# A change to a kernel

A Trainium2 kernel in raw Bass. Each change is traced through the code before it is run; then its result is given, and at the end why.

## The inputs

From the reference program:

~~~python
D_MODEL = 1024
BATCH = 1
SEQ = 2048
DEPTH = 1
PLE_DIM = 256
HEAD_DIM = 64
DIFF_HEADS = 4
DIFF_QK = 2 * HEAD_DIM
DIFF_V = 2 * HEAD_DIM
DIFF_WIDTH = DIFF_HEADS * DIFF_V
DIL_HEADS = 8
DIL_WIDTH = DIL_HEADS * HEAD_DIM
DIL_PATTERNS = ((128, 1), (512, 4), (2048, 16))
MIX_WIDTH = DIFF_WIDTH + DIL_WIDTH
Q_BLOCK = 128
NORM_EPS = 1e-6
MASK_VALUE = -1e30
IN_SPLIT_SIZES = (
    DIFF_HEADS * DIFF_QK,
    DIFF_HEADS * DIFF_QK,
    DIFF_WIDTH,
    DIL_WIDTH,
    DIL_WIDTH,
    DIL_WIDTH,
    MIX_WIDTH,
)
IN_WIDTH = sum(IN_SPLIT_SIZES)
IN_SPLIT_IDX = tuple(int(v) for v in np.cumsum(IN_SPLIT_SIZES)[:-1])
N_MIXERS = 4
EPS = 1e-6
NEG = -1e30
BIG = 1e30
T5_BUCKETS = 32
T5_MAX_DIST = 128
ATTN_HEADS = 16
HEAD_DIM_2 = D_MODEL // ATTN_HEADS
KV_HEADS = 4
GQA = ATTN_HEADS // KV_HEADS
SWA_WINDOW = 128
RWKV_HEAD = 64
RWKV_HEADS = D_MODEL // RWKV_HEAD
RWKV_LORA_W = 64
RWKV_LORA_A = 64
RWKV_GN_EPS = 64e-5
NSA_CMP_LEN = 32
NSA_CMP_STRIDE = 16
LRU_C = 8.0
def setup_inputs(seed=0):
    out = dict(first_inputs(seed))
    for name, value in second_inputs(seed + 1).items():
        if name != "x":
            out[name + "_2"] = value
    return out
def setup_inputs(seed=0):
    import zlib
    import numpy as np
    out = dict(_drawn_inputs(seed))
    spreads = {}
    factors = {'mix_norm_g': 4.568,
     'diff_q_norm_g': 8.0,
     'diff_k_norm_g': 8.0,
     'lambda_q1': 7.343,
     'lambda_k2': 8.0,
     'diff_sub_norm_g': 8.0,
     'dil_q_norm_g': 8.0,
     'dil_k_norm_g': 8.0,
     'ple_norm_g': 200.0,
     'norm_g_2': 6.755,
     'a_sinks_2': 64.0}
    for name, (base, spread) in spreads.items():
        noise = np.random.default_rng([zlib.crc32(name.encode()), seed]).standard_normal(out[name].shape)
        drawn = base * np.exp(spread * noise) if base else spread * noise
        out[name] = __import__('jax').numpy.asarray(drawn.astype(out[name].dtype))
    for name, factor in factors.items():
        out[name] = (out[name] * factor).astype(out[name].dtype)
    return out
~~~

## The kernel

This version passes the check below. Parts that the changes do not touch are left out, as marked.

~~~python
import math
from contextlib import ExitStack
import numpy as np
import concourse.bass as bass
from concourse import mybir
ALU = mybir.AluOpType
ACT = mybir.ActivationFunctionType
F32 = mybir.dt.float32
F32R = mybir.dt.float32r
BF16 = mybir.dt.bfloat16
AX_X = mybir.AxisListType.X
P = 128
# ... lines 13 to 15 left out
NT = S // P
# ... lines 17 to 84 left out
class InOutputs:
# ... lines 86 to 91 left out
    def store(self, sp, kind, col, k, stage, arrived):
        if kind == "rows":
            sp.dma_start(self.rows_v[2 * col + k // 4][k % 4], stage.rearrange("p (t n) -> p t n", n=P)).then_inc(arrived, 16)
        elif kind == "silu_cols":
# ... lines 96 to 176 left out
def first_projection(nc, c, x, gain, w, outputs, next_loads, lasting, qk):
# ... lines 178 to 273 left out
    with Phase(nc, "p") as ph:
# ... lines 275 to 305 left out
        y_lo_made = ph.sem("y_lo_made")
# ... lines 307 to 353 left out
        def _(sp):
# ... lines 355 to 375 left out
            for n in range(PRODUCTS):
# ... lines 377 to 383 left out
                if n in x_loads_at:
                    sp.wait_ge(y_lo_made, 12)
                    sp.wait_ge(acc_full, 2 * n)
                    inputs.load_x(sp, x_loads_at[n])
                if g == PAIRS_IN_ALL - 1 and form < 4:
                    sp.wait_ge(acc_full, 2 * n)
                    if form == 0:
                        sp.wait_ge(y_lo_made, 22)
# ... lines 392 to 465 left out
        def _(act):
# ... lines 467 to 475 left out
            def square_rows(t):
# ... lines 477 to 479 left out
                if t >= FIRST_TILES:
# ... lines 481 to 484 left out
                    else:
                        act.wait_ge(y_lo_made, 12)
# ... lines 487 to 503 left out
            def make_y_hi(half, form):
                if half == 1:
                    act.wait_ge(acc_full, 2 * (first_of(len(IN_PAIRS) - 1) + form) + 2)
                elif form == 5:
                    act.wait_ge(acc_full, 2 * 6 + 2)
                if form in (0, 1):
                    act.wait_ge(raw_by_dve, FIRST_TILES + NT if half == 1 else 4)
                elif form == 3:
                    act.wait_ge(t1_made, 1 + half)
                elif form == 4:
                    act.wait_ge(raw_by_dve, FIRST_TILES + NT)
                else:
                    act.wait_ge((t3_made, t4_made)[form - 5], 4 * half + 4)
                act.activation(y_at(y_hi, form, ALL), y_raw(RAW_OF_FORM[form], ALL), ACT.Copy).then_inc(y_hi_made, 1)
            def keep_p1(g, j):
# ... lines 519 to 522 left out
                else:
                    act.wait_ge(y_lo_made, 10)
# ... lines 525 to 577 left out
            make_y_hi(0, 1)
# ... lines 579 to 603 left out
            make_y_hi(0, 3)
# ... lines 605 to 611 left out
            make_y_hi(0, 6)
            make_x_hi(9)
            make_y_hi(0, 5)
# ... lines 615 to 617 left out
            for n in range(PLAIN, PRODUCTS):
# ... lines 619 to 636 left out
                if kind_of(g, 1) == "silu_cols":
                    if form in (1, 4):
                        gate(n, 1)
                    elif form == 6:
# ... lines 641 to 648 left out
                elif n in split_at:
                    make_y_hi(1, split_at[n])
# ... lines 651 to 657 left out
        def _(dve):
# ... lines 659 to 662 left out
            def make_first_lo(half):
                dve.wait_ge(y_hi_made, half + 1)
                kts = slice(2 * half, 2 * half + 2)
                dve.tensor_tensor(y_at(y_lo, 0, ALL)[:, kts], y_raw(0, ALL)[:, kts],
                                  y_at(y_hi, 0, ALL)[:, kts].bitcast(F32), ALU.subtract).then_inc(y_lo_made, 1)
# ... lines 668 to 686 left out
            def sum_t2(half, n):
                dve.wait_ge(t1_made, 1 + half)
                dve.wait_ge(y_lo_made, (5, 14)[half] + n * half)
# ... lines 690 to 694 left out
            def make_t2_lo(half, n):
                dve.wait_ge(y_hi_made, (5, 14)[half] + n + 1)
                dve.tensor_tensor(y_at(y_lo, 2, n), t2_of(half, n), y_at(y_hi, 2, n).bitcast(F32), ALU.subtract)\
                   .then_inc(y_lo_made, 1)
            def make_y_lo(half, form):
                dve.wait_ge(y_hi_made, y_need[half][form])
                dve.tensor_tensor(y_at(y_lo, form, ALL), y_raw(RAW_OF_FORM[form], ALL),
                                  y_at(y_hi, form, ALL).bitcast(F32), ALU.subtract).then_inc(y_lo_made, 1)
            def make_plain_lo(slot):
                dve.wait_ge(y_hi_made, {5: 4, 4: 5}[slot])
                dve.tensor_tensor(y_at(y_lo, slot, ALL), y_raw(RAW_OF_PLAIN[slot], ALL),
                                  y_at(y_hi, slot, ALL).bitcast(F32), ALU.subtract).then_inc(y_lo_made, 1)
            def add_parts(n, j):
# ... lines 708 to 711 left out
                elif form < 6:
# ... lines 713 to 759 left out
            make_y_lo(0, 1)
# ... lines 761 to 772 left out
            make_y_lo(0, 3)
# ... lines 774 to 776 left out
            make_y_lo(0, 6)
            make_y_lo(0, 5)
            for n in range(PLAIN, PRODUCTS):
# ... lines 780 to 799 left out
                elif n in split_at:
                    make_y_lo(1, split_at[n])
# ... lines 802 to 804 left out
        def _(pe):
# ... lines 806 to 841 left out
            for n in range(PRODUCTS):
                g, form = pair_of(n), form_of(n)
                for j in range(2):
                    if j == 0:
                        pe.wait_ge(x_lo_made, n + 1)
                        if n > 0 and (n < PLAIN + FORMS or g == len(IN_PAIRS)):
                            pe.wait_ge(y_lo_made, y_wait(n))
# ... lines 849 to 851 left out
                    elif n < PLAIN + 2:
                        wait_plain((5, 7)[n - PLAIN], j)
                    elif form == 2:
# ... lines 855 to 857 left out
                    for kt in range(4):
                        if (kt, j) == sum_place(n) and norms_in(n):
                            sum_squares(norm_before(n))
                        if n == 0 and j == 0 and kt % 2 == 0:
                            pe.wait_ge(y_lo_made, kt // 2 + 1)
# ... lines 863 to 886 left out
def second_projection(nc, c, inputs, outputs, next_inputs, handed, lasting, sq_sums):
# ... lines 888 to 925 left out
    def wait_low_room(eng, g, i, j):
        before = QUAD_OUT * g + i
# ... lines 928 to 932 left out
        elif kind_of(last[0], j) == "rows":
# ... lines 934 to 942 left out
    with Phase(nc, "s") as ph:
# ... lines 944 to 965 left out
        y_lo_made = ph.sem("y_lo_made")
# ... lines 967 to 992 left out
        def _(sp):
# ... lines 994 to 1005 left out
            for n in range(PRODUCTS):
# ... lines 1007 to 1009 left out
                if n in tables_at:
                    sp.wait_ge(y_lo_made, y_need[1][6])
                    next_inputs.load_tables(sp, tables_at[n])
                if n in raw_at:
                    sp.wait_ge(y_lo_made, y_need[1][6])
# ... lines 1015 to 1025 left out
        def _(pool):
# ... lines 1027 to 1030 left out
            for n in range(PRODUCTS):
# ... lines 1032 to 1035 left out
                if n in x_loads_at:
                    pool.wait_ge(y_lo_made, y_need[0][6])
# ... lines 1038 to 1043 left out
        def _(act):
# ... lines 1045 to 1067 left out
            def make_y_hi(half, form):
                if half == 1:
                    act.wait_ge(acc_full, 2 * (SECOND - FORMS + form) + 2)
                if form in (0, 1) and half == 1:
                    act.wait_ge(raw_by_dve, NT - READY)
                elif form in (0, 1):
                    act.wait_ge(inputs.first_kept, 2 * READY)
                elif form == 3:
                    act.wait_ge(inputs.first_t1_made, 1)
                    act.wait_ge(t1_made, 1 + half)
                elif form == 4:
                    act.wait_ge(raw_by_dve, (NT - READY) * half + 1 - half)
                else:
                    act.wait_ge((t3_made, t4_made)[form - 5], 4 * half + 2)
                act.activation(y_at(y_hi, form, ALL), y_raw(RAW_OF_FORM[form], ALL), ACT.Copy).then_inc(y_hi_made, 1)
# ... lines 1083 to 1109 left out
            make_y_hi(0, 1)
# ... lines 1111 to 1117 left out
            make_y_hi(0, 3)
# ... lines 1119 to 1122 left out
            for n in range(2, PRODUCTS):
# ... lines 1124 to 1129 left out
                for j in range(2):
                    if form == 0:
                        keep_p1(g, j)
                    elif form in FINAL_OF_FORM:
                        finish(g, FINAL_OF_FORM[form], j)
                if 2 <= n <= 4:
                    make_y_hi(0, n + 2)
# ... lines 1137 to 1142 left out
                elif n in split_at:
                    make_y_hi(1, split_at[n])
        @block.vector
        def _(dve):
# ... lines 1147 to 1166 left out
            def make_first_lo(half):
                dve.wait_ge(y_hi_made, half + 1)
                kts = slice(2 * half, 2 * half + 2)
                dve.tensor_tensor(y_at(y_lo, 0, ALL)[:, kts], y_raw(0, ALL)[:, kts],
                                  y_at(y_hi, 0, ALL)[:, kts].bitcast(F32), ALU.subtract).then_inc(y_lo_made, 1)
# ... lines 1172 to 1179 left out
            def sum_t2(half, n):
# ... lines 1181 to 1185 left out
                else:
                    dve.wait_ge(t1_made, 2)
                    if n >= 2:
                        dve.wait_ge(y_lo_made, y_need[1][1] + n - 1)
                dve.tensor_tensor(t2_at(half, n), y_raw(3, part_of(half, n)), y_raw(2, part_of(half, n)), ALU.subtract)\
                   .then_inc(t2_made, 1)
            def sum_t3_t4(half, n):
                part = part_of(half, n)
                dve.wait_ge(t2_made, 2 * half + n + 1)
                dve.wait_ge(y_lo_made, y_need[half][1])
                dve.tensor_tensor(y_raw(0, part), t2_at(half, n), y_raw(0, part), ALU.subtract).then_inc(t3_made, 1)
                dve.tensor_tensor(y_raw(1, part), y_raw(1, part), t2_at(half, n), ALU.subtract).then_inc(t4_made, 1)
            def make_t2_lo(half, n):
                dve.wait_ge(y_hi_made, y_need[half][1] + n + 1)
                part = part_of(half, n)
                dve.tensor_tensor(y_at(y_lo, 2, part), t2_at(half, n), y_at(y_hi, 2, part).bitcast(F32), ALU.subtract)\
                   .then_inc(y_lo_made, 1)
            def make_y_lo(half, form):
                dve.wait_ge(y_hi_made, y_need[half][form])
                dve.tensor_tensor(y_at(y_lo, form, ALL), y_raw(RAW_OF_FORM[form], ALL),
                                  y_at(y_hi, form, ALL).bitcast(F32), ALU.subtract).then_inc(y_lo_made, 1)
            def add_parts(n, j):
# ... lines 1208 to 1211 left out
                elif form < 6:
# ... lines 1213 to 1236 left out
            make_y_lo(0, 1)
# ... lines 1238 to 1250 left out
            make_y_lo(0, 3)
# ... lines 1252 to 1256 left out
            for n in range(2, PRODUCTS):
# ... lines 1258 to 1266 left out
                if 2 <= n <= 4:
                    make_y_lo(0, n + 2)
# ... lines 1269 to 1287 left out
                elif n in split_at:
                    make_y_lo(1, split_at[n])
        @block.tensor
        def _(pe):
# ... lines 1292 to 1310 left out
            for n in range(PRODUCTS):
                g, form = n // FORMS, n % FORMS
                half = g // len(SWA_PAIRS)
                for j in range(2):
                    if j == 0:
                        pe.wait_ge(x_lo_made, n + 1)
                        if g % len(SWA_PAIRS) == 0 and n > 0:
                            pe.wait_ge(y_lo_made, y_need[half][form])
                    if form == 2:
                        pe.wait_ge(p1_kept, 2 * g + j + 1)
                    elif n >= 2:
                        pe.wait_ge(summed, sums((n - 2) // FORMS, (n - 2) % FORMS, j) + ((n - 2) % FORMS == 5))
                    for kt in range(4):
                        if n == 0 and j == 0 and kt % 2 == 0:
                            pe.wait_ge(y_lo_made, kt // 2 + 1)
# ... lines 1326 to 1370 left out
class DilatedBias:
# ... lines 1372 to 1395 left out
    def fill(self, pool, piece):
# ... lines 1397 to 1403 left out
        elif piece == 1:
# ... lines 1405 to 1415 left out
def diff_attention(nc, c, inputs, wait_z_stored, lambdas, cols, rows, a_rows, a_sums, a_squares, bias, lasting):
# ... lines 1417 to 1427 left out
    with Phase(nc, "d") as ph:
# ... lines 1429 to 1574 left out
        def _(act):
# ... lines 1576 to 1593 left out
            def exp(m, s):
                h, t = m // NT, m % NT
                act.wait_ge(score_read[1], 2 * m + s + 1)
                sums = a_sums[:, h, t:t + 1] if s == 0 else total[:, m % 3:m % 3 + 1]
                act.activation(e[:, m % 3, s], e[:, m % 3, s], ACT.Exp, bias=neg_top[:, m % 2, s:s + 1], scale=-1.0,
                               accum_out=sums).then_inc(exped, 1)
# ... lines 1600 to 1618 left out
            for m in range(-2, UNITS + 2):
# ... lines 1620 to 1627 left out
                if m + 2 < UNITS:
                    exp(m + 2, 0)
                if m >= 2:
                    square_out(m - 2)
                if m + 2 < UNITS:
                    exp(m + 2, 1)
# ... lines 1634 to 1718 left out
        def _(pe):
            def scores(m, s, half):
# ... lines 1721 to 1723 left out
                elif (m == 1 or m % 4 == 0) and s == 0 and half == 0:
# ... lines 1725 to 1795 left out
def dilated_attention(nc, c, wait_a_stored, cols, rows, o_parts, bias, w_next, a_sums, a_squares, root, lasting,
# ... lines 1797 to 1833 left out
    with Phase(nc, "l") as ph:
# ... lines 1835 to 1880 left out
        def _(sp):
# ... lines 1882 to 1889 left out
            def load_v(pair, level, part):
# ... lines 1891 to 1904 left out
                elif part % 3 == 1:
# ... lines 1906 to 1911 left out
            for level in range(LEVELS):
                if level == 0:
                    sp.wait_ge(v_padded, 2)
                elif level == 1:
# ... lines 1916 to 1920 left out
            for n in range(TOTAL):
# ... lines 1922 to 1934 left out
                elif at == SPL:
                    wait_a_stored(sp)
                    merge_inputs.load(sp)
                elif SPL + 4 <= at < SPL + 8:
# ... lines 1939 to 2019 left out
        def _(act):
# ... lines 2021 to 2027 left out
            def exp(u):
                n, j = u // 2, u % 2
                for h in range(2):
                    own = e[:, u % 4, h, 0:width(n)]
                    act.wait_ge(top_made, 2 * u + h + 1)
                    act.activation(own, own, ACT.Exp, bias=stage[:, u % SLOTS, 2 * HD + h:2 * HD + h + 1], scale=-1.0,
                                   accum_out=stage[:, u % SLOTS, 2 * HD + 2 + h:2 * HD + 3 + h]).then_inc(exped, 1)
# ... lines 2035 to 2044 left out
            exp(0)
            exp(1)
            for n in range(TOTAL + 2):
                if n + 1 < TOTAL:
                    exp(2 * n + 2)
                if n >= 2:
                    copy_out(n - 2)
                if n + 1 < TOTAL:
                    exp(2 * n + 3)
# ... lines 2054 to 2102 left out
        def _(pe):
            def scores(n):
# ... lines 2105 to 2111 left out
                elif n % SPP == 0:
                    pe.wait_ge(parts_made, 2 * pair)
                elif n % SPL == 0:
# ... lines 2115 to 2204 left out
    def __init__(self, ph, lasting, a_rows, z1, sub_gain):
        self.a = ph.sb("a", [P, D // 2])
        self.z = ph.sb("z", [P, KT, P])
        self.gain = ph.sb("gain", [P, 2])
        self.a_loaded = lasting.sem("first_a_loaded")
        self.z_loaded = lasting.sem("first_z_loaded")
        self.gain_loaded = lasting.sem("first_gain_loaded")
        self.a_src, self.z_src, self.gain_src = a_rows.rearrange("(t p) n -> t p n", p=P)[0], z1[0], sub_gain
    def load(self, sp):
        sp.dma_start(self.a[:, :], self.a_src).then_inc(self.a_loaded, 16)
        sp.dma_start(self.z[:, :], self.z_src).then_inc(self.z_loaded, 16)
        sp.dma_start(self.gain[:, 0:1], column(self.gain_src), allow_slow_non_contiguous=True).then_inc(self.gain_loaded, 16)
class SplitWeights:
    def __init__(self, ph, carried, extra=None):
        self.carried = carried
        self.hi = ph.sb("w_hi", [P, KT, D], F32R)
        self.lo = ph.sb("w_lo", [P, KT, D], F32R)
        self.hi_made = ph.sem("w_hi_made")
        self.lo_made = ph.sems("w_lo_made", 2)
    def make_hi(self, act, kts):
        act.wait_ge(self.carried.loaded, 16 * KT)
        for kt in kts:
            act.activation(self.hi[:, kt], self.carried.raw[:, kt], ACT.Copy).then_inc(self.hi_made, 1)
    def make_lo(self, eng, kts):
        for kt in kts:
            which = kt % 2
            eng.wait_ge(self.hi_made, kt + 1)
            eng.tensor_tensor(self.lo[:, kt], self.carried.raw[:, kt], self.hi[:, kt].bitcast(F32), ALU.subtract)\
               .then_inc(self.lo_made[which], 1)
    def wait_made(self, eng, kts):
        eng.wait_ge(self.lo_made[0], (kts + 1) // 2)
        eng.wait_ge(self.lo_made[1], kts // 2)
def three_passes(pe, out, left, right, first, last):
    mm = pe.matmul(out, left[0], right[0], start=first, stop=False)
    mm = pe.matmul(out, left[0], right[1], start=False, stop=False)
    return pe.matmul(out, left[1], right[0], start=False, stop=last)
def merge_and_project(nc, c, wait_o_stored, first_in, x, w_mine, w_next, a_rows, root, o_parts, z1, x2, sq_sums, t5_table,
                      choice, by_distance, tables_out, early, lasting):
    PAIRS = DIL_HEADS // 2
    HALF_W = D // 2
    x_t = x.rearrange("(t p) d -> t p d", p=P)
    x2_t = x2.rearrange("(t p) d -> t p d", p=P)
# ... lines 2247 to 2253 stand in the diff
            eng.wait_ge(stored[s], 16 * len(range(s, NT, AHEAD)))
    with Phase(nc, "m") as ph:
        ident = c["ident"]
        w = SplitWeights(ph, w_mine)
        a = ph.sb("a", [P, AHEAD, HALF_W])
        z = ph.sb("z", [P, AHEAD, KT, P])
        xt = ph.sb("xt", [P, AHEAD, D])
        ya = ph.sb("ya", [P, HALF_W])
        yb = ph.sb("yb", [P, HALF_W])
        y = ph.sb("y", [P, KT, P])
        y_hi = ph.sb("y_hi", [P, 2, KT, P], F32R)
        y_lo = ph.sb("y_lo", [P, 2, KT, P], F32R)
        gain = first_in.gain
        bucket_values = ph.sb("bucket_values", [BUCKETS, Q_HEADS])
        chosen = ph.sb("chosen", [BUCKETS, SPREAD])
        line = ph.sb("line", [Q_HEADS, SPREAD])
        skewed = c["carry"][:, 0:4].rearrange("p a (b n) -> p (a b) n", n=WIN)
        flip = ph.sb("flip", [P, P])
        o = ph.sb("o", [P, AHEAD, 3, PAIRS * PAIR_OUT])
        small = ph.sb("small", [P, 6, 3, DIL_HEADS])
        unused = ph.sb("unused", [P, D])
        tables = c["carry"][:, 4:8].rearrange("p a (b n) -> p (a b) n", n=WIN)
        turn = ph.banks("turn", 2)
        acc = ph.banks("acc", 4)
        flat = ph.banks("flat", 2)
        a_loaded = ph.sems("a_loaded", AHEAD)
        in_loaded = ph.sems("in_loaded", AHEAD)
        z_loaded = ph.sems("z_loaded", AHEAD)
        x_loaded = ph.sems("x_loaded", AHEAD)
        gain_set = ph.sem("gain_set")
        dil_step = ph.sem("dil_step")
        exped = ph.sem("exped")
        weighed = ph.sem("weighed")
        scaled = ph.sem("scaled")
        merged = ph.sem("merged")
        a_normed = ph.sem("a_normed")
        a_turned = ph.sem("a_turned")
        b_turned = ph.sem("b_turned")
        a_gated = ph.sem("a_gated")
        b_gated = ph.sem("b_gated")
        y_hi_made = ph.sem("y_hi_made")
        y_lo_made = ph.sem("y_lo_made")
        projected = ph.sem("projected")
        added = ph.sem("added")
        squared = ph.sem("squared")
        buckets_loaded = ph.sem("buckets_loaded")
        flip_made = ph.sem("flip_made")
        line_picked = ph.sem("line_picked")
        line_made = ph.sem("line_made")
        line_masked = ph.sem("line_masked")
        line_stored = ph.sem("line_stored")
        skew_loaded = ph.sem("skew_loaded")
        flipped = ph.sem("flipped")
        tables_made = ph.sem("tables_made")
        tables_stored = ph.sem("tables_stored")
        block = ph.block()
        @block.sync
        def _(sp):
            def load_a(t):
                sp.dma_start(a[:, t % AHEAD], a_t[t]).then_inc(a_loaded[t % AHEAD], 16)
                sp.dma_start(z[:, t % AHEAD], z1[t]).then_inc(z_loaded[t % AHEAD], 16)
            def load_b(t):
                for n in range(3):
                    sp.dma_start(o[:, t % AHEAD, n], o_t[n][t]).then_inc(in_loaded[t % AHEAD], 16)
            def load_x(t):
                sp.dma_start(xt[:, t % AHEAD], x_t[t]).then_inc(x_loaded[t % AHEAD], 16)
            load_a(1)
            wait_o_stored(sp)
            load_b(0)
            load_b(1)
            load_x(0)
            sp.dma_start(bucket_values[:, :], t5_table).then_inc(buckets_loaded, 16)
# ... lines 2326 to 2333 stand in the diff
            windows = bass.AP(by_distance.tensor, by_distance.offset, [[1, P], [SPREAD, Q_HEADS], [1, WIN]])
            w.wait_made(sp, KT)
            sp.dma_start(skewed, windows).then_inc(skew_loaded, 16)
            early.load_gain(sp)
            for t in range(NT):
                if t + AHEAD < NT:
# ... lines 2340 to 2347 stand in the diff
                    sp.wait_ge(squared, t)
                    sp.wait_ge(stored[(t - 1) % AHEAD], 16 * ((t - 1) // AHEAD + 1))
                    load_x(t + 2)
                if t == 11:
                    sp.wait_ge(tables_made, 8)
                    sp.dma_start(tables_out, tables).then_inc(tables_stored, 16)
                if t == 12:
                    sp.wait_ge(tables_stored, 16)
                if 11 <= t < 15:
                    for kt in (2 * t - 22, 2 * t - 21):
                        w_next.load(sp, kt)
                if 11 <= t < 15:
                    sp.wait_ge(stored[(t - 11) % AHEAD], 16 * ((t - 11) // AHEAD + 1))
                    early.load(sp, t - 11)
        def o_of(par, n):
            return o[:, par, n].rearrange("p (a b) -> p a b", b=PAIR_OUT)[:, :, 0:2 * HD]\
                .rearrange("p a (h e) -> p a h e", e=HD)
        def stat_of(par, k):
            at = 2 * HD + 2 * k
            return o[:, par].rearrange("p n (a b) -> p n a b", b=PAIR_OUT)[:, :, :, at:at + 2]
        def small_of(k, n=None):
            full = small[:, k].rearrange("p n (a h) -> p n a h", h=2)
            return full if n is None else full[:, n]
        def arrivals(t):
            return t // AHEAD if t and t % AHEAD == 0 else t // AHEAD + 1
        def a_of(t):
            return a[:, t % AHEAD] if t else first_in.a[:, :]
        def z_of(t):
            return z[:, t % AHEAD] if t else first_in.z[:, :]
        def y_part(t, half):
            return 2 * half + t + 1 if t < 2 else 2 * t + half + 1
        def merge_dilated(eng, t):
            eng.wait_ge(scaled, 3 * t + 3)
            if t >= 1:
                eng.wait_ge(b_turned, t)
            mine = yb[:, :].rearrange("p (a h e) -> p a h e", a=PAIRS, h=2)
            eng.tensor_tensor(mine, o_of(t % AHEAD, 0), o_of(t % AHEAD, 1), ALU.add).then_inc(merged, 1)
            eng.wait_ge(merged, 2 * t + 1)
            eng.tensor_tensor(mine, mine, o_of(t % AHEAD, 2), ALU.add).then_inc(merged, 1)
        def make_y_lo(eng, t, half):
            at = slice(4 * half, 4 * half + 4)
            eng.wait_ge(y_hi_made, y_part(t, half))
            eng.tensor_tensor(y_lo[:, t % 2, at], y[:, at], y_hi[:, t % 2, at].bitcast(F32), ALU.subtract)\
                .then_inc(y_lo_made, 1)
        @block.gpsimd
        def _(pool):
            pool.memset(flip[:, :], 0.0).then_inc(flip_made, 1)
            pool.wait_ge(flip_made, 1)
            pool.affine_select(out=flip[:, :], in_=flip[:, :], compare_op=ALU.not_equal, fill=1.0,
                               base=-(P - 1), pattern=[[1, P]], channel_multiplier=1).then_inc(flip_made, 1)
# ... lines 2398 to 2410 stand in the diff
                act.wait_ge(dil_step, 6 * t + 3)
                act.activation(small[:, 1], small[:, 0], ACT.Exp).then_inc(exped, 1)
            def make_y_hi(t, half):
                at = slice(4 * half, 4 * half + 4)
                if t >= 2:
                    act.wait_ge(projected, t - 1)
                act.wait_ge((a_gated, b_gated)[half], t + 1)
                act.activation(y_hi[:, t % 2, at], y[:, at], ACT.Copy).then_inc(y_hi_made, 1)
            w.make_hi(act, range(0, 3))
            make_y_hi(0, 0)
            w.make_hi(act, range(3, 4))
            make_y_hi(1, 0)
            w.make_hi(act, range(4, 6))
            exp(0)
            w.make_hi(act, range(6, KT))
            act.wait_ge(line_picked, 1)
            act.activation(line[:, :], flat[0:Q_HEADS, 0, 0:SPREAD], ACT.Copy).then_inc(line_made, 1)
            make_y_hi(0, 1)
# ... lines 2429 to 2442 stand in the diff
                act.activation(unused[:, :], xt[:, t % AHEAD], ACT.Square, accum_out=sq_sums[:, t:t + 1])\
                   .then_inc(squared, 1)
        @block.vector
        def _(dve):
            def weigh_top(t):
                par = t % AHEAD
                dve.wait_ge(in_loaded[par], 48 * (t // AHEAD + 1))
                neg = stat_of(par, 0)
                dve.tensor_tensor(small_of(2, 0), neg[:, 0], neg[:, 1], ALU.min).then_inc(dil_step, 1)
                dve.wait_ge(dil_step, 6 * t + 1)
                dve.tensor_tensor(small_of(2, 1), small_of(2, 0), neg[:, 2], ALU.min).then_inc(dil_step, 1)
                dve.wait_ge(dil_step, 6 * t + 2)
                for n in range(3):
                    ins = dve.tensor_tensor(small_of(0, n), small_of(2, 1), neg[:, n], ALU.subtract)
                ins.then_inc(dil_step, 1)
            def weigh_rest(t):
                par = t % AHEAD
                tot = stat_of(par, 1)
                dve.wait_ge(exped, t + 1)
                dve.tensor_tensor(small_of(3), small_of(1), tot, ALU.mult).then_inc(dil_step, 1)
                dve.wait_ge(dil_step, 6 * t + 4)
                dve.tensor_reduce(small[:, 4, 0], small[:, 3].rearrange("p n h -> p h n"), AX_X, ALU.add)\
                   .then_inc(dil_step, 1)
                dve.wait_ge(dil_step, 6 * t + 5)
                dve.reciprocal(small[:, 4, 1], small[:, 4, 0]).then_inc(dil_step, 1)
                dve.wait_ge(dil_step, 6 * t + 6)
                for n in range(3):
                    dve.tensor_tensor(small[:, 5, n], small[:, 1, n], small[:, 4, 1], ALU.mult).then_inc(weighed, 1)
                dve.wait_ge(weighed, 3 * t + 3)
                for n in range(3):
                    dve.tensor_tensor(o_of(par, n), o_of(par, n),
                                      small_of(5, n).unsqueeze(3).to_broadcast([P, PAIRS, 2, HD]), ALU.mult)\
                       .then_inc(scaled, 1)
            def norm_differential(t):
                dve.wait_ge(first_in.a_loaded if t == 0 else a_loaded[t % AHEAD], 16 * arrivals(t))
                if t >= 1:
                    dve.wait_ge(a_turned, t)
                dve.tensor_tensor(ya[:, :].rearrange("p (h e) -> p h e", h=DIFF_HEADS),
                                  a_of(t).rearrange("p (h e) -> p h e", h=DIFF_HEADS),
                                  root[:, :, t:t + 1].to_broadcast([P, DIFF_HEADS, 2 * HD]), ALU.mult)\
                   .then_inc(a_normed, 1)
            def turned_blocks(bank):
                return turn[:, bank].rearrange("p (b n) -> p b n", n=P)
            def gate_a(t):
                if t >= 1:
                    dve.wait_ge(y_lo_made, y_part(t - 1, 0))
                dve.wait_ge(first_in.z_loaded if t == 0 else z_loaded[t % AHEAD], 16 * arrivals(t))
                dve.wait_ge(a_turned, t + 1)
                dve.scalar_tensor_tensor(out=y[:, 0:4], in0=turned_blocks(0), scalar=gain[:, 1:2],
                                         in1=z_of(t)[:, 0:4], op0=ALU.mult, op1=ALU.mult).then_inc(a_gated, 1)
            def gate_b(t):
                if t >= 1:
                    dve.wait_ge(y_lo_made, y_part(t - 1, 1))
                dve.wait_ge(b_turned, t + 1)
                dve.tensor_tensor(y[:, 4:8], turned_blocks(1), z_of(t)[:, 4:8], ALU.mult).then_inc(b_gated, 1)
            def move_table(n):
                dve.wait_ge(flipped, n + 1)
                dve.tensor_copy(tables[:, 2 * n:2 * n + 2].rearrange("p h n -> p (h n)"), flat[:, n % 2])\
                   .then_inc(tables_made, 1)
            norm_differential(0)
            dve.wait_ge(first_in.gain_loaded, 16)
            dve.tensor_scalar(gain[:, 1:2], gain[:, 0:1], 1.0 - LAM_INIT, None, ALU.mult).then_inc(gain_set, 1)
            w.make_lo(dve, (0,))
            dve.wait_ge(gain_set, 1)
            gate_a(0)
            norm_differential(1)
            w.make_lo(dve, (1,))
            make_y_lo(dve, 0, 0)
            gate_a(1)
            w.make_lo(dve, (2, 3))
            make_y_lo(dve, 1, 0)
            weigh_top(0)
            weigh_rest(0)
            merge_dilated(dve, 0)
            w.make_lo(dve, (4, 5))
            gate_b(0)
            w.make_lo(dve, (6,))
            make_y_lo(dve, 0, 1)
            weigh_top(1)
            weigh_rest(1)
            merge_dilated(dve, 1)
            w.make_lo(dve, (7,))
            norm_differential(2)
            gate_b(1)
            gate_a(2)
            make_y_lo(dve, 1, 1)
# ... lines 2529 to 2549 stand in the diff
                                  xt[:, t % AHEAD], ALU.add).then_inc(added, 1)
                if 2 <= t < 10:
                    move_table(t - 2)
        @block.tensor
        def _(pe):
            w_hi, w_lo = w.hi, w.lo
            def turn_a(t):
                pe.wait_ge(a_normed, t + 1)
                if t >= 1:
                    pe.wait_ge(a_gated, t)
                for b in range(4):
                    mm = pe.transpose(turn[:, 0, b * P:(b + 1) * P], ya[:, b * P:(b + 1) * P], ident[:, :])
                mm.then_inc(a_turned, 1)
            def turn_b(t):
                pe.wait_ge(merged, 2 * (t + 1))
                if t >= 1:
                    pe.wait_ge(b_gated, t)
                for b in range(4):
                    mm = pe.transpose(turn[:, 1, b * P:(b + 1) * P], yb[:, b * P:(b + 1) * P], ident[:, :])
                mm.then_inc(b_turned, 1)
            def flip_table(n):
                if n == 0:
                    pe.wait_ge(flip_made, 2)
                    pe.wait_ge(skew_loaded, 16)
                if n >= 2:
                    pe.wait_ge(tables_made, n - 1)
                pe.matmul(flat[:, n % 2], flip[:, :], skewed[:, 2 * n:2 * n + 2].rearrange("p h n -> p (h n)"),
                          start=True, stop=True).then_inc(flipped, 1)
            def project(t, kts):
                for kt in kts:
                    if t < 2:
                        w.wait_made(pe, kt + 1)
                    for n in range(2):
                        at = slice(n * BANK, (n + 1) * BANK)
                        mm = three_passes(pe, acc[:, 2 * (t % 2) + n], (y_hi[:, t % 2, kt], y_lo[:, t % 2, kt]),
                                          (w_hi[:, kt, at], w_lo[:, kt, at]), kt == 0, kt == KT - 1)
                return mm
            def project_half(t, half, between=(), behind=2):
                pe.wait_ge(y_lo_made, y_part(t, half))
                if t >= 2 and half == 0:
                    pe.wait_ge(added, t - 1)
                project(t, range(4 * half, 4 * half + behind))
                for step, tile in between:
                    step(tile)
                mm = project(t, range(4 * half + behind, 4 * half + 4))
                if half == 1:
                    mm.then_inc(projected, 1)
            def pick_line(t):
                pe.wait_ge(buckets_loaded, 32)
                pe.matmul(flat[0:Q_HEADS, 0, 0:SPREAD], bucket_values[:, :], chosen[:, :], start=True, stop=True)\
                  .then_inc(line_picked, 1)
            turn_a(0)
            turn_a(1)
            project_half(0, 0)
            project_half(1, 0, ((pick_line, 0), (turn_b, 0)), 1)
# ... lines 2605 to 2611 stand in the diff
                if t + 1 < NT:
                    turn_a(t + 1)
                    turn_b(t + 1)
                project_half(t, 1)
                if t < 10:
                    flip_table(t - 2)
    return wait_x2_stored
class GateInputs:
    AHEAD = 4
    ROOTED_FIRST = 12
    def __init__(self, ph, x2, emb, norm_gain, xt):
        self.x2_t = x2.rearrange("(t p) d -> t p d", p=P)
        self.emb_t = emb.rearrange("(t p) d -> t p d", p=P)
        self.norm_gain = norm_gain
        self.xt = xt
        self.et = ph.sb("et", [P, self.AHEAD, emb.shape[1]])
        self.gain_all = ph.sb("gain_all", [P, D])
        self.inv = ph.sb("inv", [P, NT])
        self.half_down = ph.sb("half_down", [P, 1])
        self.root_step = ph.sem("root_step")
        self.rooted = ph.sem("rooted")
        self.x_loaded = ph.sems("x_loaded", self.AHEAD)
        self.gain_loaded = ph.sem("gain_loaded")
    def load(self, sp, t):
        slot = t % self.AHEAD
        sp.dma_start(self.xt[:, slot], self.x2_t[t]).then_inc(self.x_loaded[slot], 16)
        sp.dma_start(self.et[:, slot], self.emb_t[t]).then_inc(self.x_loaded[slot], 16)
    def make_roots(self, pool, sq_sums, part):
        at = (slice(0, self.ROOTED_FIRST), slice(self.ROOTED_FIRST, NT))[part]
        own = self.inv[:, at]
        if part == 0:
            pool.memset(self.half_down[:, :], -0.5).then_inc(self.root_step, 1)
        pool.tensor_scalar(own, sq_sums[:, at], 1.0 / D, EPS, ALU.mult, ALU.add).then_inc(self.root_step, 1)
        pool.wait_ge(self.root_step, 2 + part)
        pool.tensor_tensor(own, own, self.half_down[:, 0:1].to_broadcast([P, at.stop - at.start]), ALU.pow)\
            .then_inc(self.rooted, 1)
    def load_gain(self, sp):
        sp.dma_start(self.gain_all[:, :], row_on_all(self.norm_gain, P)).then_inc(self.gain_loaded, 16)
def gate_and_embed(nc, c, wait_x2_stored, sq_sums, w_mine, emb, w_proj, early, x3, sq_sums3, swa_inputs, swa_gain):
    E = emb.shape[1]
    ET = E // P
    x3_t = x3.rearrange("(t p) d -> t p d", p=P)
# ... lines 2654 to 2972 left out
def window_and_project(nc, c, inputs, handed, wait_gates_stored, v2, z2, x3, final_gain, result):
# ... lines 2974 to 2979 left out
    with Phase(nc, "w") as ph:
# ... lines 2981 to 3030 left out
        y_lo_made = ph.sem("y_lo_made")
# ... lines 3032 to 3093 left out
        def _(pool):
            def make_y_lo(hh):
                t, at = hh // 2, slice(4 * (hh % 2), 4 * (hh % 2) + 4)
                pool.wait_ge(y_hi_made, hh + 1)
                pool.tensor_tensor(y_lo[:, t % 2, at], y[:, at], y_hi[:, t % 2, at].bitcast(F32), ALU.subtract)\
                    .then_inc(y_lo_made, 1)
# ... lines 3100 to 3133 left out
            for u in range(STEPS + LATE):
# ... lines 3135 to 3138 left out
                if side_at(u, 7) is not None:
                    make_y_lo(side_at(u, 7))
# ... lines 3141 to 3143 left out
        def _(act):
            def exp(s):
                t, p = s // PAIRS, s % PAIRS
                at = slice(first_key(t), WIN + 1)
                act.wait_ge(biased, 2 * (s + 1))
                if s >= 3:
                    act.wait_ge(turned, s - 2)
                if s >= PAIRS:
                    act.wait_ge(inverted, (s - PAIRS) // 4 + 1)
                for j in range(2):
                    act.activation(e[:, s % 3, j, at], e_in[:, 2 * p + j, at], ACT.Exp, bias=neg[:, s % 3, j:j + 1], scale=-1.0,
                                   accum_out=total[:, 2 * p + j:2 * p + j + 1]).then_inc(exped, 1)
# ... lines 3156 to 3163 left out
            def make_y_hi(hh):
                t, at = hh // 2, slice(4 * (hh % 2), 4 * (hh % 2) + 4)
                act.wait_ge(gated, hh + 1)
                if t >= 2:
                    act.wait_ge(projected, 2 * (t - 1))
                act.activation(y_hi[:, t % 2, at], y[:, at], ACT.Copy).then_inc(y_hi_made, 1)
# ... lines 3170 to 3176 left out
            for u in range(-3, STEPS + LATE):
                if 0 <= u + 2 < STEPS:
                    exp(u + 2)
# ... lines 3180 to 3183 left out
                if side_at(u, 8) is not None:
                    make_y_hi(side_at(u, 8))
# ... lines 3186 to 3190 left out
        def _(dve):
            def bias_and_top(s):
# ... lines 3193 to 3199 left out
                elif s >= 3:
# ... lines 3201 to 3231 left out
            def norm(m):
# ... lines 3233 to 3241 left out
                if m >= 2:
                    dve.wait_ge(y_lo_made, m - 1)
# ... lines 3244 to 3277 left out
        def _(pe):
# ... lines 3279 to 3331 left out
            def project(t, n, quarter, last):
                if t == 0 and n == 0:
                    pe.wait_ge(w_lo_made, 2 * quarter + 2)
                pe.wait_ge(y_lo_made, 2 * t + quarter // 2 + 1)
# ... lines 3336 to 3431 left out
~~~

## The check

Each version is built for the chip and then run in the instruction-level simulator with its race detector on. The run must end, and the outputs must be finite and agree with the reference within bounds. A version can fail by a data race, a semaphore race, a deadlock, NaN or inf, wrong values, a read of memory that it has not written, or a refusal by the build. The simulator fills memory that was never written with NaN and refuses most reads of bytes that still belong to an earlier tile. The race detector takes semaphore waits and drains, with what follows from them, as order. Queue order serves between TensorE's matmuls and transposes, except in the row-tile case below; on another engine it does not order a compute instruction's write after an earlier compute instruction's read, whatever the distance. It also counts as data races, when nothing orders them, two engines on one PSUM bank and 32-partition quadrant, reads included; two matmuls from different row tiles of one tiling mode into one bank and quadrant; and two Pool instructions in which different Q7 cores both read or both write the same 16 partitions, the cores being counted from each operand's start partition. A wait on an engine's compute instruction covers its earlier compute instructions. Most reads of SBUF or PSUM bytes last written under another tensor's name are refused, padding included.

## Change 1, to the kernel above

~~~diff
--- before.py
+++ after.py
@@ -2247,7 +2247,7 @@
     a_t = a_rows.rearrange("(t p) n -> t p n", p=P)
     o_t = [o.rearrange("(t p) a b -> t p (a b)", p=P) for o in o_parts]
     AHEAD = 3
-    FIRST = 3
+    FIRST = 4
     stored = lasting.sems("x2_stored", AHEAD)
     def wait_x2_stored(eng):
         for s in range(AHEAD):
@@ -2326,8 +2326,11 @@
             sp.dma_start(chosen[:, :], choice).then_inc(buckets_loaded, 16)
             load_a(2)
             load_b(2)
+            load_a(3)
             load_x(1)
             load_x(2)
+            sp.wait_ge(merged, 2)
+            load_b(3)
             sp.wait_ge(line_masked, 2)
             sp.dma_start(by_distance, line[:, :]).then_inc(line_stored, 16)
             sp.wait_ge(line_stored, 16)
@@ -2340,8 +2343,9 @@
                     sp.wait_ge(merged, 2 * (t + 1))
                     sp.wait_ge(a_gated, t + 1)
                     sp.wait_ge(b_gated, t + 1)
-                    load_a(t + AHEAD)
-                    load_b(t + AHEAD)
+                    if t:
+                        load_a(t + AHEAD)
+                        load_b(t + AHEAD)
                 sp.wait_ge(added, t + 1)
                 sp.dma_start(x2_t[t], xt[:, t % AHEAD]).then_inc(stored[t % AHEAD], 16)
                 if t >= 1 and t + 2 < NT:
@@ -2398,13 +2402,16 @@
             pool.wait_ge(line_made, 1)
             pool.memset(line[:, 0:P], MASKED).then_inc(line_masked, 1)
             pool.memset(line[:, 2 * P:3 * P], MASKED).then_inc(line_masked, 1)
-            for t in range(FIRST, NT):
-                merge_dilated(pool, t)
-                make_y_lo(pool, t, 0)
-                make_y_lo(pool, t, 1)
+            for t in range(FIRST - 1, NT):
+                if t >= FIRST:
+                    merge_dilated(pool, t)
+                else:
+                    pool.wait_ge(y_lo_made, 2 * t)
                 if t == early.ROOTED_FIRST + 1:
                     pool.wait_ge(squared, early.ROOTED_FIRST)
                     early.make_roots(pool, sq_sums, 0)
+                make_y_lo(pool, t, 0)
+                make_y_lo(pool, t, 1)
         @block.scalar
         def _(act):
             def exp(t):
@@ -2429,14 +2436,19 @@
             exp(1)
             make_y_hi(1, 1)
             for t in range(NT):
-                if 2 <= t + 1 < NT:
-                    make_y_hi(t + 1, 0)
-                if t == 1:
-                    exp(t + 2)
-                if 2 <= t + 1 < NT:
+                if t == 0:
+                    exp(2)
+                    make_y_hi(2, 0)
+                elif t == 1:
+                    exp(3)
+                    make_y_hi(2, 1)
+                    make_y_hi(3, 0)
+                elif t + 1 < NT:
+                    if t > 2:
+                        make_y_hi(t + 1, 0)
                     make_y_hi(t + 1, 1)
-                if t != 1 and t + 2 < NT:
-                    exp(t + 2)
+                    if t + 2 < NT:
+                        exp(t + 2)
                 act.wait_ge(added, t + 1)
                 if t >= 1:
                     act.wait_ge(squared, t)
@@ -2529,21 +2541,24 @@
             weigh_top(2)
             weigh_rest(2)
             merge_dilated(dve, 2)
+            make_y_lo(dve, 2, 0)
             norm_differential(3)
             for t in range(NT):
-                if 2 < t + 1 < NT:
-                    gate_a(t + 1)
-                    gate_b(t + 1)
-                if t == 1:
-                    make_y_lo(dve, 2, 0)
-                if 2 < t + 2 < NT:
-                    weigh_top(t + 2)
-                    weigh_rest(t + 2)
                 if t == 1:
                     gate_b(2)
+                    weigh_top(3)
+                    gate_a(3)
                     make_y_lo(dve, 2, 1)
-                if 3 < t + 2 < NT:
-                    norm_differential(t + 2)
+                    weigh_rest(3)
+                    merge_dilated(dve, 3)
+                elif 1 < t and t + 1 < NT:
+                    if t > 2:
+                        gate_a(t + 1)
+                    gate_b(t + 1)
+                    if t + 2 < NT:
+                        weigh_top(t + 2)
+                        weigh_rest(t + 2)
+                        norm_differential(t + 2)
                 dve.wait_ge(projected, t + 1)
                 dve.wait_ge(x_loaded[t % AHEAD], 16 * (t // AHEAD + 1))
                 dve.tensor_tensor(xt[:, t % AHEAD], acc[:, 2 * (t % 2):2 * (t % 2) + 2].rearrange("p a b -> p (a b)"),
@@ -2605,7 +2620,7 @@
             project_half(0, 1, ((turn_b, 1), (turn_a, 2)), 3)
             project_half(1, 1)
             project_half(2, 0, ((turn_b, 2), (turn_a, 3)))
-            project_half(2, 1, ((turn_b, 3),))
+            project_half(2, 1, ((turn_b, 3),), 3)
             flip_table(0)
             for t in range(3, NT):
                 project_half(t, 0)
~~~

### Trace

1. The hunks, in order.
   - `FIRST = 3` becomes 4, so Pool's first merge is tile 4.
   - sync, before the loop: adds `load_a(3)` (a, z slot 0), a wait on `merged` 2, and `load_b(3)` (o slot 0).
   - sync loop: skips those loads at t = 0.
   - Pool: the loop runs from 3. Tile 3 waits `y_lo_made` 6 in place of a merge, and `make_roots` moves ahead of tile 13's `make_y_lo`.
   - ACT: the order of `exp` and `make_y_hi` in the first trips changes.
   - DVE: `make_y_lo(dve, 2, 0)` moves before the loop. Trip 1 takes `weigh_top(3)`, `gate_a(3)`, `weigh_rest(3)` and `merge_dilated(dve, 3)`. Later trips are regrouped.
   - PE: `project_half(2, 1)` takes three k-tiles before `turn_b(3)`.

2. `load_a(3)`. Does slot 0 of `a` or `z` still have a reader? `a_of(t)` and `z_of(t)` use `first_in` at t = 0, so tile 3 is the first user of slot 0. `arrivals(3)` = 3 // 3 = 1, so `a_loaded[0]` and `z_loaded[0]` are waited at 16, which this load gives. At sync trip t = 3, `load_a(6)` waits `a_gated` 4 and `b_gated` 4, which follow tile 3's last reads. Closed.

3. `load_b(3)` overwrites o slot 0. Tile 0's last accesses are in `weigh_top(0)`, `weigh_rest(0)` (the `scaled` multiplies among them) and `merge_dilated(dve, 0)`, all on DVE. The second merge add raises `merged` to 2, and a wait on it covers the earlier DVE instructions. `weigh_top(0)` has by then passed its wait at 48, so the new increments cannot satisfy it. `weigh_top(3)` waits 48 * 2 = 96, all six DMAs. Closed.

4. Can sync's wait for `merged` 2 form a cycle? It stands before the line store and the skew load. `merge_dilated(0)` needs `exp(0)`, w hi pieces 0 to 5, lo pieces 0 to 3, `gate_a(0)`, `gate_a(1)` and loads already issued. ACT waits `line_picked` only after `exp(0)`, and `pick_line` needs the bucket loads issued earlier. `flip_table(0)`, which needs `skew_loaded`, comes far later on PE. No cycle.

5. Counts of `y_hi_made`. `y_part` gives (0,0)=1, (1,0)=2, (0,1)=3, (1,1)=4, (2,0)=5, (2,1)=6, (3,0)=7, (3,1)=8. ACT makes four before the loop, then (2,0) at t = 0, (2,1) and (3,0) at t = 1, (3,1) at t = 2, (4,0) and (4,1) at t = 3. At t = 14 it makes both halves of 15. The `exp` order is 2, 3, 4, ..., with 15 at t = 13. All agree.

6. Counts of `y_lo_made`. DVE makes 1 to 6. Pool at t = 3 runs `pool.wait_ge(y_lo_made, 2 * t)`, that is 6, then makes 7 and 8. Without that wait two engines could reach one value in either order; with it Pool's first increment follows DVE's last. From tile 4 Pool alone continues.

7. DVE before the loop: `make_y_lo(dve, 2, 0)` waits `y_hi_made` 5. ACT reaches it after `exp(2)` (`dil_step` 15, raised by `weigh_top(2)`), with `projected` 1 and `a_gated` 3. Does `projected` 1 need a later DVE step? `project_half(0, 1)` needs y_lo 3, `merged` 4, `b_gated` 1, `a_normed` 3, `a_gated` 2 and w lo 7, all earlier on DVE. `added` 1 comes after, and ACT waits it only after `make_y_hi(2, 0)`. Closed. y_lo slot 0 is free, since `projected` 1 ends tile 0's reads.

8. DVE trip 1.
   - `gate_b(2)` needs `b_turned` 3, from `turn_b(2)` inside `project_half(2, 0)`, which needs y_lo 5, `added` 1 and `merged` 6. All are earlier.
   - `weigh_top(3)` raises `dil_step` to 21, and ACT's `exp(3)` needs just that.
   - `gate_a(3)` waits y_lo 5 and `a_turned` 4. `turn_a(3)` stands in the same `project_half(2, 0)` and needs `a_normed` 4 and `a_gated` 3, both done.
   - `make_y_lo(dve, 2, 1)` needs `y_hi_made` 6, behind `exp(3)` and `b_gated` 3.
   - `weigh_rest(3)` needs `exped` 4. The merge needs `scaled` 12 and `b_turned` 3.
   No wait points forward.

9. Is the early `gate_a(3)` a write over a live read? It writes `y[:, 0:4]`. `make_y_hi(2, 0)` and `make_y_lo(2, 0)` read those bytes, and both are covered by y_lo 5. `make_y_hi(2, 1)` reads only `y[:, 4:8]`. `turn` bank 0 is not rewritten until `turn_a(4)` waits `a_gated` 4, so no PSUM bank conflict arises.

10. The scratch `small`. `weigh_top(3)` rewrites rows 0 and 2; `exp(2)` read row 0, and `weigh_rest(2)` waited `exped` 3. Row 5 of tile 2 is released by `scaled` 9 in `merge_dilated(dve, 2)`, and of tile 3 by `scaled` 12. From tile 4 the merge is Pool's. Does DVE then rewrite row 5 in `weigh_rest(5)` unordered? `gate_b(4)` precedes it and waits `b_turned` 5, which follows `merged` 10 and so `scaled` 15. Closed.

11. The merge handover. DVE takes `merged` to 8. Pool's `merge_dilated(4)` waits `scaled` 15 and `b_turned` 4, and `turn_b(3)` waited `merged` 8. So both the `merged` increments and the `yb` overwrite are ordered.

12. PE: `project_half(2, 1)` waits y_lo 6, runs kt 4 to 6, then `turn_b(3)` needs `merged` 8 and `b_gated` 3. DVE does the merge before its wait on `projected` 2. kt 7 follows and raises `projected` to 3. The accumulation order within the bank is unchanged.

13. DVE trip 2: `gate_b(3)` needs y_lo 6 and `b_turned` 4. `weigh_top(4)` needs `in_loaded[1]` 96; sync issues `load_b(4)` at t = 1 after `merged` 4, before that trip's `added` wait. `norm_differential(4)` needs `a_loaded[1]` 32 and `a_turned` 4. Trip 3: `gate_a(4)` needs y_lo 7 and `a_turned` 5. `turn_b(4)` needs Pool's merge 4, which follows Pool's y_lo 8; ACT's `make_y_hi(3, 1)` needs only `b_gated` 4 and `projected` 2. Closed.

14. Pool's moved `make_roots` at t = 13 waits `squared` 12 before y_lo of tile 13. Does square 11 need tile 13's y_lo? It needs `added` 12, hence `projected` 12: y_lo 24 and `merged` 26 for `turn_b(12)`. Pool has done both. DVE trip 11 needs gates of 12 and the weighing of 13, and ACT makes y_hi 12 and `exp(13)` before its square. None waits for tile 13's y_lo. `sq_sums[:, 0:12]` is written by then.

15. The last trips: DVE at t = 14 gates 15, and t = 15 only adds. ACT at t = 15 only squares. Sync loads tiles 4 to 15 at t = 1 to 12. Each tile is weighed, normed, gated and merged once. Engines, operands and tile sizes are ones already in use; no buffer grows.

16. The riskiest new access is `load_b(3)` over o slot 0, closed by `sp.wait_ge(merged, 2)`. The riskiest handover is `y_lo_made`, closed by Pool's wait at 6. No fault stands, so the forecast is a pass.

Verdict before the run: it passes the check (chance of passing: 90 in 100).

### Result

The version passed the check. It also gave the right result on a Trainium2 chip.

## Why change 1 passed

A near version failed with a semaphore race:

~~~text
SemaphoreRace: PE (I-25485) waits for semaphore $112 m_y_lo_made >= 6, which can be met by DVE (I-24814) (incremented it to 6) and also by Pool (I-24354) (incremented it to 7): on hardware the wait may pass after either.
~~~

From that version to this one:

~~~diff
--- before.py
+++ after.py
@@ -2406,4 +2406,6 @@
                 if t >= FIRST:
                     merge_dilated(pool, t)
+                else:
+                    pool.wait_ge(y_lo_made, 2 * t)
                 if t == early.ROOTED_FIRST + 1:
                     pool.wait_ge(squared, early.ROOTED_FIRST)
~~~

The easiest place to break was the handover of `y_lo_made` from DVE to Pool. DVE makes counts 1 to 6; Pool makes 7 onward, starting with tile 3.

In the older order `gate_a(3)` came on DVE after `make_y_lo(dve, 2, 1)`. ACT's `make_y_hi(3, 0)`, which waits `a_gated` 4, and so Pool's wait at `y_hi_made` 7, followed DVE's sixth part. The change puts `gate_a(3)` before `make_y_lo(dve, 2, 1)`, and ACT issues `make_y_hi(2, 1)` and `make_y_hi(3, 0)` back to back. With FIRST at 4, Pool also no longer merges tile 3. Nothing else printed then holds Pool's first part behind DVE's sixth.

The near version lacked only `else: pool.wait_ge(y_lo_made, 2 * t)`. Its message says PE's wait for `m_y_lo_made >= 6` can be met by DVE (to 6) or Pool (to 7). Likely these are `project_half(2, 1)`, `make_y_lo(dve, 2, 1)` and `make_y_lo(pool, 3, 0)`.

The rule is the message's: a wait that either of two unordered increments can meet is a race. At t = 3 the added line waits for 6, so Pool increments only after DVE. What the near version would do on a chip is not run.

The trace in hindsight. Step 6 decided it: Pool's wait at `y_lo_made` 6 puts its first increment after DVE's last, and the near version's message confirms that two engines could otherwise meet one value. Step 6 did not say why the moved `gate_a(3)` makes that wait necessary; step 9 checked that move only for memory. The pass agrees with the deadlock closures in steps 4, 7, 8 and 14 and the `load_b(3)` closure in step 3. The verdict rested on printed lines.

To carry over. When a change moves the step that releases a second engine's increments ahead of the first engine's last increment on the same semaphore, check that the second engine's own increments are still ordered after that last one, for instance by a wait for its count, or after the waits they could otherwise meet.
